# A change to a kernel

A Trainium2 kernel in raw Bass. Each change is traced through the code before it is run; then its result is given, and at the end why.

## The inputs

From the reference program:

~~~python
D_MODEL = 1024
BATCH = 1
SEQ = 512
DEPTH = 2
MLA_HEADS = 4
MLA_Q_LORA = 256
MLA_KV_LORA = 128
MLA_D_NOPE = 128
MLA_D_ROPE = 64
MLA_D_V = 128
ROPE_THETA = 10000.0
DIFF_HEADS = 4
DIFF_D_QK = 64
DIFF_D_V = 2 * DIFF_D_QK
SSD_HEADS = 16
SSD_HEAD_DIM = 64
SSD_D_INNER = SSD_HEADS * SSD_HEAD_DIM
SSD_GROUPS = 4
SSD_STATE = 128
SSD_CONV = 4
SSD_CHUNK = 128
SSD_CONV_DIM = SSD_D_INNER + 2 * SSD_GROUPS * SSD_STATE
D_MIX = MLA_HEADS * MLA_D_V + DIFF_HEADS * DIFF_D_V + SSD_D_INNER
IN_SIZES = (MLA_Q_LORA, MLA_KV_LORA, MLA_D_ROPE,
            DIFF_HEADS * 2 * DIFF_D_QK, DIFF_HEADS * 2 * DIFF_D_QK, DIFF_HEADS * DIFF_D_V,
            SSD_D_INNER, SSD_CONV_DIM, SSD_HEADS)
N_IN = sum(IN_SIZES)
MOE_GROUPS = 4
MOE_EXPERTS_PER_GROUP = 8
N_EXPERTS = MOE_GROUPS * MOE_EXPERTS_PER_GROUP
MOE_TOP_K = 2
D_EXPERT = 512
MOE_BLOCK = 128
Q_BLOCK = 128
NORM_EPS = 1e-6
SUBLN_EPS = 1e-5
kernel_name = 'hybrid_mla_diff_ssd_hmoe'
~~~

The reference program's inputs, by name, type and shape:

~~~text
x: float32 [1, 512, 1024]
c: float32 [1, 1024]
positions: int32 [1, 512]
w_ada: float32 [2, 1024, 6144]
b_ada: float32 [2, 6144]
norm1_w: float32 [2, 1024]
w_in: float32 [2, 1024, 5072]
mla_q_norm_w: float32 [2, 256]
mla_w_uq: float32 [2, 256, 768]
mla_kv_norm_w: float32 [2, 128]
mla_w_ukv: float32 [2, 128, 1024]
diff_lambda: float32 [2, 4, 64]
diff_subln_w: float32 [2, 128]
ssd_conv_w: float32 [2, 4, 2048]
ssd_conv_b: float32 [2, 2048]
ssd_dt_bias: float32 [2, 16]
ssd_a_log: float32 [2, 16]
ssd_d: float32 [2, 16]
ssd_norm_w: float32 [2, 1024]
w_out: float32 [2, 2048, 1024]
norm2_w: float32 [2, 1024]
router_w_group: float32 [2, 1024, 4]
router_b_group: float32 [2, 4]
router_w_expert: float32 [2, 1024, 32]
router_b_expert: float32 [2, 32]
exp_w_gate: float32 [2, 32, 1024, 512]
exp_w_up: float32 [2, 32, 1024, 512]
exp_w_down: float32 [2, 32, 512, 1024]
final_norm_w: float32 [1024]
~~~

## The kernel

This version passes the check below. Parts that the changes do not touch are left out, as marked.

~~~python
import math
from contextlib import ExitStack
import numpy as np
import concourse.bass as bass
from concourse import mybir
F32 = mybir.dt.float32
F32R = mybir.dt.float32r
BF16 = mybir.dt.bfloat16
I32 = mybir.dt.int32
U32 = mybir.dt.uint32
ALU = mybir.AluOpType
ACT = mybir.ActivationFunctionType
AX = mybir.AxisListType.X
P = 128
T, D, L = 512, 1024, 2
TT, KT = T // P, D // P
NH = 4
# ... lines 18 to 32 left out
V_MAX = 44
LANES_A, CAP_A, CAP_B, N_A = 64, 64, 32, 9
OUT_OF_RANGE = 1 << 14
NEXT_LAYER = 44
SMALL_CYCLES = 46
CH = 512
CHE = KT * CH
# ... lines 40 to 74 left out
def shape_constants():
# ... lines 76 to 100 left out
    lam = np.array([[0.8 - 0.6 * math.exp(-0.3 * l), 1.0 - (0.8 - 0.6 * math.exp(-0.3 * l)), l * NE * P] for l in range(L)], np.float32)
    eids = np.zeros((1, 48), np.int32)
    eids[0, NEXT_LAYER:NEXT_LAYER + L] = [min(l + 1, L - 1) for l in range(L)]
# ... lines 104 to 135 left out
CHUNKS = [("I", j) for j in range(10)] + ["U"] + [("A", j) for j in range(4, 12)] \
# ... lines 137 to 145 left out
LARGE, SMALL = 3, 3
L_HALF, L_UP, L_DOWN = 1, 2, 3
LANDED = (32, 32, 16)
S_HALF, S_UP, S_DOWN = 1, 2, 3
def hybrid_kernel(nc, x, c, positions, w_ada, b_ada, norm1_w, w_in, mla_q_norm_w, mla_w_uq, mla_kv_norm_w, mla_w_ukv,
# ... lines 151 to 154 left out
    with ExitStack() as ctx:
# ... lines 156 to 166 left out
        RING = sb("ring", [P, 2, CHE])
        OV = sb("ov", [P, 4 * CHE])
        X = sb("x_sb", [P, TT, D])
        HT = sb("ht", [P, KT, T])
        MOD = sb("mod", [P, 6, D])
        YA = sb("ya", [P, 2, NH, T])
        F = sb("f_area", [P, 6144])
        TRIG = sb("trig", [P, T])
        CON = sb("con", [P, C_N])
        IDB = sb("ident_bf", [P, P], BF16)
        CMB = sb("causal_bf", [P, P], BF16)
        GSEL = sb("group_sel", [P, 16], F32R)
        BC = sb("bc", [P, B_N])
        COLS = sb("cols", [P, R_N])
        NW2C = sb("norm2_cols", [P, KT])
        MCOL = sb("mod_cols", [P, 2 * KT])
        COND = sb("cond", [P, KT])
        SM = sb("small", [P, 832])
        WR = sb("w_router", [P, KT, NG + NE])
        PAY = sb("pay", [P, TT, 2, 4], F32R)
        TBI = sb("tables", [P, 6, V_MAX + 1], I32)
        EBC = sb("small_experts", [1, 2, V_MAX], I32)
        EID = sb("eid", [1, 48], I32)
        GIDX = sb("gidx", [P, 1], U32)
        SIDX = [sb(f"sidx{s}", [P, 1], U32) for s in range(2)]
        WIDX = [sb(f"widx{k}", [P, 1], U32) for k in range(3)]
        WROW0 = sb("first_rows", [P, 3], U32)
        SLOT = [RING[:, 0, :], RING[:, 1, :]] + [OV[:, j * CHE:(j + 1) * CHE] for j in range(4)]
        def ov(at, *shape):
            n = int(np.prod(shape))
            v = OV[:, at:at + n]
            return v if len(shape) == 1 else v.rearrange("p (a b) -> p a b", a=shape[0])
        def fa(at, *shape):
            n = int(np.prod(shape))
            v = F[:, at:at + n]
            return v if len(shape) == 1 else v.rearrange("p (a b) -> p a b", a=shape[0])
        XS, Z, BTOK, BT, CT = ov(0, TT, DI), ov(4096, TT, DI), ov(8192, TT, T), ov(10240, SG, T), ov(12288, SG, T)
        CV = [ov(14336, T), ov(14848, T)]
        SX = [ov(15360, T), ov(15872, T)]
        ST, XW, XD = fa(0, DI), fa(1024, DI), fa(2048, DI)
        MT = [fa(3072, 4, P), fa(3584, 4, P)]
        DQT, DKT = YA[:, 1], YA[:, 0]
        DVT = ov(14336, TT, T)
        CQT, CKVT, KPE, QN, QP, KN, VT = ov(0, 2, T), ov(1024, T), ov(1536, T), ov(2048, NH, T), ov(4096, NH, T), \
            ov(6144, NH, T), ov(8192, TT, T)
        PB = [ov(10240 + 512 * j, T) for j in range(4)]
        PB2 = [ov(10240 + 1024 * j, 2, T) for j in range(2)] + [fa(5120, 2, T)]
        PT = ov(12288, TT, T)
        YT1, YT2, JSS = fa(4096, 512), fa(4608, 512), fa(5120, 256)
        DTG, WDT = fa(4096, T), fa(5248, KT, 2 * SH)
        ROT = fa(3072, T)
        DIST = fa(0, TT, T)
        SQB, RSB = fa(2048, T), fa(2560, T)
        CS = [fa(3584 + 512 * m, T) for m in range(3)]
# ... lines 221 to 227 stand in the diff
        H2T, H2R = HT, [fa(4096, D), fa(5120, D), MOD[:, 1], MOD[:, 4]]
        JUNK2 = MOD[:, 0]
        SNW = MOD[:, 1]
        def rounded(name, region, first, *shape):
            return nc.alloc_sbuf_tensor_at(name, [P, *shape], F32R, offset=at[region] + 4 * first)
        def at_slot(j):
            return ("ring", j * CHE) if j < 2 else ("ov", (j - 2) * CHE)
        W_L = [rounded(f"w_low{j}", *at_slot(j), CHE) for j in range(6)]
        W_H = [rounded(f"w_high{k}", "f_area", 2048 * k, 2048) for k in range(2)]
        yaf = YA[:, :, :, :].rearrange("p a h t -> p (a h t)")
        htf = HT[:, :, :].rearrange("p k t -> p (k t)")
        HN_H, HN_L = rounded("hn_high", "ht", 0, KT, T), rounded("hn_low", "mod", 2 * D, KT, T)
        IN_H = [rounded(f"in_high{k}", "ov", 4096 + 2048 * k, 2048) for k in range(2)] + W_H[0:2]
        HF = YA[:, :, :, :].rearrange("p a h t -> p (a h) t")
        SPLIT_H = [rounded(f"tile_high{k}", *a, KT, P) for k, a in enumerate((("ov", 0), ("ya", 0), ("ov", 1024), ("ov", 2048), ("ov", 3072)))]
        SPLIT_AT = (0, 1, 0, 2, 1, 0, 2, 3, 0, 2, 3, 4)
        OUT_H = [rounded(f"out_high{k}", "ov", a, 4, CH) for k, a in enumerate((14336, 12288))]
        Y = [HT[:, 0:4], HT[:, 4:8], YA[:, 1], YA[:, 0]]
        Y_H = [rounded(f"y_high{k}", "f_area", 2048 * k, 4, T) for k in range(2)]
        Y_L = [rounded(f"y_low{k}", a, b, 4, T) for k, (a, b) in enumerate((("ht", 0), ("ht", 2048), ("ya", 2048), ("ya", 0)))]
        XG, YL, YS = MOD[:, 2], MOD[:, 4, 0:512], MOD[:, 4, 512:1024]
        XT = MOD[:, 3].rearrange("p (k t) -> p k t", k=KT)
        HL, HS = MOD[0:64, 1, 0:512], MOD[64:128, 1, 0:512]
        HLT, HST = (MOD[:, 1, a:a + 256].rearrange("p (k t) -> p k t", k=4) for a in (512, 768))
        WL, WS = MOD[0:64, 0, 768:768 + V_MAX], MOD[64:128, 0, 768:768 + V_MAX]
        G2L, G2S = fa(4096, CH), fa(4608, CH)
        SMALL_SLOTS = [RING[:, 0, :], RING[:, 1, :], SLOT[5], fa(0, CHE), htf, yaf]
        RL = [rounded(f"lanes{n}", "ht", P * n, P) for n in range(8)]
        CYCV = [rounded(f"cycles{n}", "ht", 1536 + 176 * n, 4, V_MAX) for n in range(8)]
        CB = [SLOT[s][:, a:a + 2048] for s in (2, 4) for a in (0, 2048)]
        SEL = CON[:, C_SEL:C_SEL + 1]
        ID, UU, SU, ONE = (CON[:, a:a + P] for a in (C_ID, C_U, C_SU, C_ONE))
        def sm(at, *shape):
            n = int(np.prod(shape))
            v = SM[:, at:at + n]
            if len(shape) == 2:
                v = v.rearrange("p (a b) -> p a b", a=shape[0])
            return v
        SS, MS, RS = sm(0, TT), sm(4, TT), sm(8, TT)
        DTT, ADT, ACS, NACS, EACS, DEND, ETOT, STMP = (sm(16 + 64 * k, TT, SH) for k in range(8))
        ANEG = sm(528, SH)
        MX, NB_, SE, RR = sm(544, 4), sm(548, 4), sm(552, 4), sm(556, 4)
        LAM, LT, SUBW = sm(560, 1), sm(561, 2), sm(563, 1)
        SSG, MSG, RSG = (sm(768 + 16 * k, TT, SG) for k in range(3))
        POSQ = sm(816, TT)
        LPR = F[:, 5120:5248]
        ACHL, DECAY = rounded("acs_parts", "f_area", 5120, 2 * TT * SH), rounded("decay_rows", "mod", 0, 4, P)
        ROWS = F[0:R_N, 5504:5632]
        CROW = F[0:KT, 4096:4224]
        RM, RV, RP_, RW, R1, R2, R3, R4 = (sm(576 + 4 * k, TT) for k in range(8))
# ... lines 278 to 283 left out
        EL, LM, OH1, OH2, MM = (YA[:, 1, k // 4, 128 * (k % 4):128 * (k % 4) + 128].rearrange("p (t e) -> p t e", t=TT) for k in range(5))
        KROW, KEQ = YA[0:NE, 1, 3, 256:288], YA[0:NE, 1, 3, 288:320]
        KSET = YA[0:NE, 1, 3, 320:416].rearrange("p (s e) -> p s e", s=3)
        KTHR = YA[0:NE, 1, 3, 416:464]
        KBEF = YA[0:NE, 1, 3, 464:496]
        rtf = YA[:, 0].rearrange("p h t -> p (h t)")
# ... lines 290 to 299 left out
        PS = [BANKS[:, b, :] for b in range(8)]
# ... lines 301 to 393 left out
        s_large = sem("s_large")
        s_smalls = sem("s_smalls")
# ... lines 396 to 425 left out
        s_adq = kept_sem("s_adq")
# ... lines 427 to 439 left out
        N_PAR, N_PAR2 = 16 * 7, 16 * 11
# ... lines 441 to 448 left out
            eng.wait_ge(free, k)
        def turned_out(eng, name):
            _, free, k = tr_bank(name)
            eng.wait_ge(free, k)
        def flat(v):
            return v.rearrange("p a b -> p (a b)")
        def last_group(n):
            name = CHUNKS[n]
            if name == "U":
                return s_acc, ACC[("V", 3)] + 1
            if name[0] == "A":
                return s_acc, ACC[name] + 1
            if name[0] == "O":
                return (s_ou, 2 * name[1] + 2) if name[1] < 3 else (s_o, TT)
            j = name[1]
            if j in (4, 5):
                return s_z, 4 * (j - 3)
            tile = (("X", 4 * j + 3) if j < 4 else
                    (("DV", "DQ", "DK")[j - 6], 3) if j < 9 else ("C", 3))
            return s_acc, ACC[tile] + 1
        def tiles4(bank):
            return bank[:, :].rearrange("p (k j) -> p k j", k=4)
        def out_half(buf, v):
            return buf[:, :].rearrange("p (f n) -> p f n", f=4)[:, :, (v % 2) * CH:(v % 2 + 1) * CH]
        def in_half(buf, u):
            if u >= X_UNITS:
                return buf[:, (u % 2) * 2048:(u % 2 + 1) * 2048].rearrange("p (k n) -> p k n", k=4)
            return buf[:, :].rearrange("p (k n) -> p k n", k=KT)[:, :, (u % 2) * 256:(u % 2) * 256 + 256]
        def in_place(u):
            if u >= X_UNITS:
                return IN_H[2 + u % 2][:, :].rearrange("p (k n) -> p k n", k=4)
            return IN_H[u % 2][:, :].rearrange("p (k n) -> p k n", k=KT)
        def split_tile(buf, name):
            return buf[:, :].rearrange("p (k n) -> p k n", k=KT)[:, :, name[1] * P:(name[1] + 1) * P]
        def split_slot(name):
            return chunk_slot(CHN[("I", {"DQ": 7, "DK": 8, "C": 9}[name[0]])])
        def in_slot(u):
            return chunk_slot(CHN[("I", u // 2)])
        def tile_cols(v, t):
            return v[:, t * P:(t + 1) * P]
        def every_nth(v, n, k):
            return v.rearrange("p (d k) -> p k d", k=n)[:, k, :]
        def cycle_counts(eng):
            eng.wait_ge(s_eid, 1)
            return [eng.value_load(EID[0:1, k:k + 1], min_val=2, max_val=V_MAX - 1) for k in (SMALL_CYCLES, 41)]
        @block.sync
        def _(sp):
            sp.dma_start(CON[:, :], k_const).then_inc(s_con, 16)
            sp.dma_start(CROW, c.rearrange("a (k p) -> (a k) p", p=P)).then_inc(s_con, 16)
            sp.dma_start(EID[:, :], k_eid).then_inc(s_con, 16)
# ... lines 499 to 506 stand in the diff
                                      (R_CB, 16, ssd_conv_b[layer]), (R_QN, 2, mla_q_norm_w[layer]), (R_KN, 1, mla_kv_norm_w[layer]),
                                      (R_SUB, 1, diff_subln_w[layer])):
# ... lines 509 to 515 stand in the diff
            with sp.Fori(0, L) as l:
                def rows(w, o, n):
                    return w[bass.ds(l, 1), :, o:o + n].rearrange("a (k p) n -> p (a k) n", p=P)
                def load_chunk(n):
                    name, dst, landed = CHUNKS[n], SLOT[chunk_slot(n)], s_load[chunk_slot(n)]
                    if n >= 2:
                        sp.wait_ge(*last_group(n - 2))
                    tiles = dst.rearrange("p (k n) -> p k n", k=KT)
                    if name[0] == "A":
                        sp.dma_start(tiles, rows(w_ada, name[1] * CH, CH)).then_inc(landed, 16)
                    elif name == ("I", 9):
                        for a, b, o in ((0, 448, 0), (448, 480, 416), (480, 512, 384)):
                            sp.dma_start(tiles[:, :, a:b], rows(w_in, o, b - a)).then_inc(landed, 16)
                    elif name[0] == "I":
                        sp.dma_start(tiles, rows(w_in, IN_COLS[name[1]], CH)).then_inc(landed, 16)
                    elif name == "U":
                        uq = dst[:, 0:2048].rearrange("p (k h n) -> p k h n", k=2, h=NH)
                        for k in range(2):
                            src = mla_w_uq[bass.ds(l, 1), k * P:(k + 1) * P, :].rearrange("a p (h n) -> (a p) h n", h=NH)
                            for a, b, o in ((0, 192, 0), (192, 224, 160), (224, 256, 128)):
                                sp.dma_start(uq[:, k, :, a:b], src[:, :, o:o + b - a]).then_inc(landed, 16)
                        sp.dma_start(dst[:, 2048:3072],
                                     mla_w_ukv[bass.ds(l, 1)].rearrange("a p n -> (a p) n")).then_inc(landed, 16)
                    else:
                        j = name[1]
                        sp.dma_start(dst.rearrange("p (f n) -> p f n", f=4),
                                     w_out[bass.ds(l, 1), OUT_ROWS[j] * 512:(OUT_ROWS[j] + 1) * 512, :]
                                     .rearrange("a (f p) n -> p (a f) n", p=P)).then_inc(landed, 16)
                small = [(BC[:, B_LAM:B_LAM + 256], diff_lambda[bass.ds(l, 1)].rearrange("a k d -> a (k d)").partition_broadcast(P)),
                         (WDT[:, :, :], rows(w_in, O_DT - SH, 2 * SH)),
                         (WR[:, :, 0:NG], router_w_group[bass.ds(l, 1)].rearrange("a (p k) n -> p (a k) n", p=P)),
                         (WR[:, :, NG:], router_w_expert[bass.ds(l, 1)].rearrange("a (p k) n -> p (a k) n", p=P))]
                for at, n, w in ((B_DTB, SH, ssd_dt_bias), (B_ALOG, SH, ssd_a_log), (B_D, SH, ssd_d),
                                 (B_RB, NG, router_b_group), (B_RB + NG, NE, router_b_expert), (B_LI, 3, k_lam)):
                    small.append((BC[:, at:at + n], w[bass.ds(l, 1)].partition_broadcast(P)))
                small.append((NW2C[:, :], norm2_w[bass.ds(l, 1)].rearrange("a (p k) -> p (a k)", p=P)))
                assert 16 * len(small) == N_PAR2
                load_chunk(0)
                load_chunk(1)
                for dst, src in small:
                    sp.dma_start(dst, src).then_inc(s_par2, 16)
                def load_bias(a, b):
                    sp.dma_start(MOD[:, a:b, :].rearrange("p a n -> p (a n)"),
                                 b_ada[bass.ds(l, 1), a * D:b * D].partition_broadcast(P)).then_inc(s_bada, 16)
                sp.dma_start(POSR.bitcast(I32), positions.partition_broadcast(P)).then_inc(s_pos, 16)
                for n in range(2, 4):
                    load_chunk(n)
                sp.dma_start(SNW, ssd_norm_w[bass.ds(l, 1)].partition_broadcast(P)).then_inc(s_late, 16)
                for n in range(4, NCH):
                    load_chunk(n)
                    if n == CHN[("A", 4)]:
                        load_bias(2, 6)
                def load_small_down(s, e):
                    sp.dma_start(SMALL_SLOTS[4 + s].rearrange("p (k n) -> p k n", k=4),
                                 exp_w_down[bass.ds(l, 1), bass.ds(e, 1)].rearrange("a b (p k) n -> p (a b k) n", p=P)).then_inc(s_small[4 + s], 16)
                def load_small_half(m, e, h):
                    ks = slice(4 * h, 4 * h + 4)
                    w = (exp_w_gate, exp_w_up)[m // 2][bass.ds(l, 1), bass.ds(e, 1)]
                    sp.dma_start(SMALL_SLOTS[m].rearrange("p (k n) -> p k n", k=KT)[:, ks, :],
                                 w.rearrange("a b (p k) n -> p (a b k) n", p=P)[:, ks, :]).then_inc(s_small[2 * h + m % 2], 16)
                def store_normed(t):
                    sp.wait_ge(*((s_h2, t + 1) if t < 2 else (s_xs, t - 1)))
                    sp.dma_start(h2_rows[t * P:(t + 1) * P, :], H2R[t]).then_inc(s_h2st, 16)
                store_normed(0)
                sp.wait_ge(s_o, TT)
                sp.dma_start(routing(0, R_ALL), k_route).then_inc(s_route, 16)
                store_normed(1)
                store_normed(2)
                store_normed(3)
                for h in range(2):
                    for m in range(4):
                        load_small_half(m, 1 + m % 2, h)
                sp.wait_ge(s_tab, 1)
                for s in range(2):
                    load_small_down(s, 1 + s)
                sp.wait_ge(s_tab, 2)
                both, total = (sp.value_load(EID[0:1, k:k + 1], min_val=1, max_val=V_MAX - 1) for k in (42, 43))
                def load_smalls(i, sets):
                    e = [sp.value_load(EBC[0:1, s, bass.ds(i + 1, 1)], min_val=0, max_val=NE - 1) for s in sets]
                    for h, unit in enumerate((S_HALF, S_UP)):
                        sp.wait_ge(s_smalls, i * SMALL + unit)
                        for m in (0, 2):
                            for s in sets:
                                load_small_half(m + s, e[s], h)
                    sp.wait_ge(s_smalls, i * SMALL + S_DOWN)
                    for s in sets:
                        load_small_down(s, e[s])
                def no_more(s, loaded):
                    for k, each in ((s, 32), (2 + s, 32), (4 + s, 16)):
                        sp.wait_ge(s_small[k], loaded * each + each)
                        sp.sem_inc(s_small[k], each * V_MAX)
                with sp.Fori(0, both) as i:
                    load_smalls(i, (0, 1))
# ... lines 609 to 625 stand in the diff
                sp.sem_inc(s_end, 1)
                sp.wait_ge(s_end, l * 5 + 5)
                sp.sem_inc(s_tick, 1)
                numbers = sorted(q.num for q in layer_sems)
                firsts = [n for n in numbers if n - 1 not in numbers]
                lasts = [n for n in numbers if n + 1 not in numbers]
                for a, b in zip(firsts, lasts):
                    sp.sem_clear(range(a, b + 1))
                sp.sem_inc(s_clr, 1)
            sp.dma_start(MOD[:, 0], final_norm_w.rearrange("(a d) -> a d", a=1).partition_broadcast(P)).then_inc(s_fw, 16)
            for t in range(TT):
                sp.wait_ge(s_fout, t + 1)
                sp.dma_start(out[0, t * P:(t + 1) * P, :], X[:, t, :]).then_inc(s_fst, 16)
            sp.wait_ge(s_fst, 16 * TT)
            for q in s_ada:
                sp.wait_ge(q, 16 * (L + 1))
            sp.wait_ge(s_par, N_PAR * (L + 1))
        @block.gpsimd
        def _(pool):
            pool.wait_ge(s_con, 80)
            half = CON[:, C_HALF:C_HALF + 1]
            half_matrix_rows = [w.rearrange("l e (p h k) n -> (l e p h) (k n)", p=P, h=2) for w in (exp_w_gate, exp_w_up)]
            down_rows = exp_w_down.rearrange("l e (p k) n -> (l e p) (k n)", p=P)
            half_rows = expert_rows.rearrange("t (h n) -> (t h) n", h=2)
            def rstd(dst, src, n, done):
                pool.tensor_tensor(dst, src, half.broadcast_to([P, n]), ALU.pow).then_inc(done, 1)
            for t in range(TT):
                pool.wait_ge(s_msx, t + 1)
                rstd(RS[:, t:t + 1], MS[:, t:t + 1], 1, s_rsx)
            with pool.Fori(0, L) as l:
                for cc in range(TT):
                    pool.wait_ge(s_msg, cc + 1)
                    rstd(RSG[:, cc, :], MSG[:, cc, :], SG, s_rsg)
                def load_large_half(h, rows):
                    for k in range(2):
                        pool.indirect_dma_start(SLOT[2 + k][:, h * 2048:(h + 1) * 2048], None, half_matrix_rows[k],
                                                bass.IndirectOffsetOnAxis(ap=rows, axis=0),
                                                bounds_check=2 * L * NE * P - 1, oob_is_err=False).then_inc(s_wa[h], 16)
                def load_large_down(rows):
                    pool.indirect_dma_start(SLOT[4], None, down_rows, bass.IndirectOffsetOnAxis(ap=rows, axis=0),
                                            bounds_check=L * NE * P - 1, oob_is_err=False).then_inc(s_wa[2], 16)
                pool.wait_ge(s_lam, 2)
                pool.wait_ge(s_ya, 2 * NH)
                for h in range(2):
                    load_large_half(h, WROW0[:, 1 + h:2 + h])
                load_large_down(WROW0[:, 0:1])
                for t in range(TT):
                    pool.wait_ge(s_ms, t + 1)
                    rstd(RS[:, t:t + 1], MS[:, t:t + 1], 1, s_rs)
                pool.wait_ge(s_xr, TT)
# ... lines 676 to 678 left out
                def gather(rows):
                    pool.indirect_dma_start(XG, None, h2_rows, bass.IndirectOffsetOnAxis(ap=rows, axis=0),
# ... lines 681 to 686 left out
                smalls, more = cycle_counts(pool)
# ... lines 688 to 690 left out
                def next_column(dst, c, i, k, ahead=1):
                    pool.tensor_copy(dst, TBI[:, c, bass.ds(i + ahead, 1)].bitcast(U32)).then_inc(s_pch, 1)
                    after(s_pch, i * 4 + (1 + k))
                def next_matrices(i):
                    for h, unit in enumerate((L_HALF, L_UP)):
                        after(s_large, i * LARGE + unit)
# ... lines 697 to 702 left out
                def next_down(i):
                    after(s_large, i * LARGE + L_DOWN)
                    next_column(WIDX[2][:, :], 1, i, 4)
                    load_large_down(WIDX[2][:, 0:1])
                def next_slots(s, i):
                    after(s_sd[s], i * 16)
                    pool.tensor_copy(SIDX[s][:, :], TBI[:, 2 + s, bass.ds(i, 1)].bitcast(U32)).then_inc(s_slot[s], 1)
                def store(s, done, i):
                    after(done, i + 2)
                    after(s_slot[s], i + 1)
                    pool.indirect_dma_start(half_rows, bass.IndirectOffsetOnAxis(ap=SIDX[s][:, 0:1], axis=0), (YL, YS)[s], None,
# ... lines 714 to 730 left out
                with pool.Fori(1, smalls) as i:
                    cycle(i, False, True, True)
                with pool.Fori(smalls, more) as i:
                    cycle(i, False, False, True)
                cycle(more, False, False, False)
                after(s_gd, more * 16 + 32)
                for q, each in zip(s_wa, LANDED):
                    after(q, more * each + each)
                after(s_sd[1], smalls * 16)
                after(s_sd[0], more * 16 + 16)
# ... lines 741 to 750 left out
        def _(act):
            act.wait_ge(s_pro, 1)
            act.activation(COND[:, :], PS[2][:, 0:KT], ACT.Silu).then_inc(s_proa, 1)
            def quarters_ahead(before):
                for j in range(4):
                    act.wait_ge(s_adq, before + (j + 1))
                    act.activation(ADS[j], PS[ADA_BANK[j]][:, :], ACT.Copy).then_inc(s_adc, 1)
# ... lines 758 to 769 left out
            for l in range(L):
# ... lines 771 to 788 left out
                def in_high(u):
# ... lines 790 to 798 left out
                    act.activation(in_place(u), in_half(SLOT[in_slot(u)], u), ACT.Copy).then_inc(s_inh, 1)
# ... lines 800 to 848 left out
                def tile_high(name):
# ... lines 850 to 856 left out
                    act.activation(SPLIT_H[SPLIT_AT[n]][:, :, :], split_tile(SLOT[split_slot(name)], name), ACT.Copy).then_inc(s_inh, 1)
# ... lines 858 to 912 left out
                def filled(name):
# ... lines 914 to 926 left out
                    elif kind == "Y":
                        bank, free, _ = acc_ready(name)
                        act.activation(HT[:, 4 * (m % 2):4 * (m % 2) + 4, m // 2 * P:(m // 2 + 1) * P], tiles4(bank), ACT.Copy).then_inc(free, 1)
# ... lines 930 to 938 left out
                def out_high(v):
# ... lines 940 to 944 left out
                    act.activation(OUT_H[v % 2][:, :, :], out_half(SLOT[n % 2], v), ACT.Copy).then_inc(s_wh, 1)
# ... lines 946 to 997 left out
                def large(i):
                    act.wait_ge(s_large, i * LARGE + L_UP)
# ... lines 1000 to 1002 left out
                def small(i):
                    act.wait_ge(s_smalls, i * SMALL + S_UP)
# ... lines 1005 to 1007 left out
                smalls, more = cycle_counts(act)
                with act.Fori(0, smalls) as i:
                    large(i)
                    small(i)
                with act.Fori(smalls, more) as i:
                    large(i)
                large(more)
# ... lines 1015 to 1024 left out
        def _(dve):
# ... lines 1026 to 1058 left out
            def modulation_columns(copied, order):
                dve.wait_ge(s_adc, copied)
# ... lines 1061 to 1070 left out
            for l in range(L):
# ... lines 1072 to 1086 left out
                def in_low(u):
                    dve.wait_ge(s_inh, u + 1)
                    dve.tensor_tensor(in_half(W_L[in_slot(u)], u), in_half(SLOT[in_slot(u)], u), in_place(u).bitcast(F32),
# ... lines 1090 to 1173 left out
                def tile_low(name):
                    n, slot = SPLIT[name], split_slot(name)
                    dve.wait_ge(s_inh, 2 * X_UNITS - 4 + n + 1)
                    dve.tensor_tensor(split_tile(W_L[slot], name), split_tile(SLOT[slot], name),
                                      SPLIT_H[SPLIT_AT[n]][:, :, :].bitcast(F32), ALU.subtract).then_inc(s_inl, 1)
                for cc in range(TT):
# ... lines 1180 to 1185 left out
                    for g in range(SG):
# ... lines 1187 to 1194 left out
                        hf, hs = g // 2, slice(8 * (g // 2), 8 * (g // 2) + 8)
                        cols = slice(512 * hf, 512 * hf + 512)
# ... lines 1197 to 1292 left out
                def out_low(v):
                    slot = CHN[("O", v // 2)] % 2
                    dve.wait_ge(s_wh, v + 1)
                    dve.tensor_tensor(out_half(W_L[slot], v), out_half(SLOT[slot], v), OUT_H[v % 2][:, :, :].bitcast(F32), ALU.subtract).then_inc(s_wl, 1)
                for u in range(UNITS_A + 4):
# ... lines 1298 to 1303 left out
                    if norm_at(u - 1):
                        h = (u - 9) // 4
                        dve.wait_ge(s_rst, h + 1)
                        signal(dve.scalar_tensor_tensor(YA[:, 1, h, :], PS[7][:, :], SUBW, RSB, ALU.mult, ALU.mult), s_ya)
# ... lines 1308 to 1325 left out
                    if values_at(u) and u >= 22:
                        h = (u - 22) // 4
                        dve.wait_ge(s_pv, NH + h + 1)
                        signal(dve.tensor_copy(YA[:, 0, h, :], PS[7][:, :]), s_ya)
# ... lines 1330 to 1339 left out
                def residual(t):
                    dve.wait_ge(s_o, t + 1)
                    for q in range(2):
                        cols = slice(q * CH, (q + 1) * CH)
# ... lines 1344 to 1429 left out
                dve.tensor_copy(EID[0:1, SMALL_CYCLES:SMALL_CYCLES + 1], small)
                dve.tensor_scalar(EID[0:1, 43:44], small, -1.0, None, ALU.add)
                link(dve.tensor_scalar(EID[0:1, 42:43], both, -1.0, None, ALU.add))
                link(dve.tensor_scalar(LMX[0:1, :], blocks(0), -2.0, small, ALU.add, ALU.max))
                signal(dve.tensor_scalar(EID[0:1, 41:42], LMX[0:1, :], 1.0, None, ALU.add), s_eid)
# ... lines 1435 to 1453 left out
                chosen = YA[:, 1, 0, 256:512].rearrange("p (s n) -> p s n", s=2)
                picks = [YA[:, 1, 2, 256:512], YA[:, 1, 3, 0:256]]
# ... lines 1456 to 1496 left out
                smalls, more = cycle_counts(dve)
# ... lines 1498 to 1504 left out
                def gated(i, q, done, up, w, h):
                    dve.wait_ge(q, i + 1)
                    dve.scalar_tensor_tensor(h, up, w[:, bass.ds(i, 1)], h, ALU.mult, ALU.mult).then_inc(done, 1)
                def large_out(i):
                    dve.wait_ge(s_slot[0], i + 1)
                    dve.wait_ge(s_large, i * LARGE + L_DOWN)
                    dve.tensor_tensor(YL, PS[3][:, :], G2L, ALU.mult).then_inc(s_yea, 1)
                def small_out(i):
                    dve.wait_ge(s_slot[1], i + 1)
                    dve.wait_ge(s_smalls, i * SMALL + S_DOWN)
# ... lines 1515 to 1517 left out
                for h in range(2):
                    cols = MOD[:, 5, h * CH:(h + 1) * CH]
                    dve.tensor_copy(G2L[64 * h:64 * h + 64, :], cols[64 * h:64 * h + 64, :])
                    for s in range(2):
                        rows = slice(64 * s + 32 * h, 64 * s + 32 * h + 32)
                        ins = dve.tensor_copy(G2S[rows, :], cols[rows, :])
                link(ins)
                with dve.Fori(0, smalls) as i:
                    gated(i, s_gs, s_ha, PS[2][0:64, :], WL, HL)
                    gated(i, s_gsb, s_hb, PS[5][64:128, :], WS, HS)
                    turned_rows(i + 2)
                    large_out(i)
                    small_out(i)
                with dve.Fori(smalls, more) as i:
                    gated(i, s_gs, s_ha, PS[2][0:64, :], WL, HL)
                    turned_rows(i + 2)
                    large_out(i)
                gated(more, s_gs, s_ha, PS[2][0:64, :], WL, HL)
                large_out(more)
                dve.sem_inc(s_end, 1)
                dve.wait_ge(s_clr, l + 1)
                dve.sem_inc(s_tick, 1)
                after_clear = [links_before]
                def in_order(ins):
                    after_clear[0] += 1
                    ins.then_inc(s_prov, 1)
                    dve.wait_ge(s_prov, l * (TT + 2) + after_clear[0])
                for t in range(TT):
                    dve.wait_ge(s_cmb[t], l * 16 + 16)
                    in_order(dve.tensor_tensor(CB[t][:, 0:D], CB[t][:, 0:D], CB[t][:, D:2 * D], ALU.add))
                    dve.tensor_tensor(X[:, t, :], X[:, t, :], CB[t][:, 0:D], ALU.add).then_inc(s_res, 1)
                    if t == 0:
                        modulation_columns(l * 5 + 10, in_order)
                    else:
                        mean_ahead(t - 1, l * TT + TT)
                for t in range(TT):
                    normed_ahead(t, l * TT + TT)
                    if t == 0:
                        mean_ahead(TT - 1, l * TT + TT)
            dve.wait_ge(s_fw, 16)
            dve.wait_ge(s_hr, L * TT + TT)
            for t in range(TT):
                dve.tensor_tensor(X[:, t, :], HR[t], MOD[:, 0], ALU.mult).then_inc(s_fout, 1)
        @block.tensor
        def _(pe):
            pe.wait_ge(s_con, 80)
            pe.transpose(PS[2][:, 0:KT], CROW, ID[0:KT, 0:KT]).then_inc(s_pro, 1)
            pe.wait_ge(s_proa, 1)
            ln = dict(start=True, stop=True)
            def groups_of_four(bank, slot):
                w = slot.rearrange("p (k n) -> p k n", k=KT)
                for k in range(KT):
                    g = k % 4
                    ins = pe.matmul(bank[32 * g:32 * g + 32, :], COND[:, k:k + 1].broadcast_to([P, 32]), w[:, k, :],
                                    start=(k < 4), stop=(k >= 4), tile_position=(0, 32 * g))
                return ins
# ... lines 1574 to 1584 stand in the diff
                    for b in range(4):
                        ins = pe.matmul(PS[4][:, 4 * j + b:4 * j + b + 1], ADS[j][:, b * P:(b + 1) * P], SEL, **ln)
                ins.then_inc(s_adm, 1)
# ... lines 1588 to 1594 stand in the diff
                    if k >= 2:
                        pe.wait_ge(free, k - 1)
                    return bank
                def begin_tr(name):
                    bank, free, k = tr_bank(name)
                    if k >= 2:
                        pe.wait_ge(free, k - 1)
                    return bank
                def chunk(name):
                    n = CHN[name]
                    pe.wait_ge(s_load[chunk_slot(n)], slot_count(n))
                    return SLOT[chunk_slot(n)]
                def tile_of(v, t):
                    return v[:, t * P:(t + 1) * P]
                def turn(bank, blocks, done):
                    for j, v in enumerate(blocks):
                        ins = pe.transpose(bank[:, j * P:(j + 1) * P], v, ID)
                    ins.then_inc(done, 1)
                def ada(j):
                    slot = chunk(("A", j))
                    groups_of_four(begin(("A", j)), slot).then_inc(s_acc, 1)
                def ada_sum(j):
                    bank = begin(("B", j))
                    pe.wait_ge(s_mrow, j - 3)
                    pe.matmul(bank[:, :], SEL.broadcast_to([P, P]), APS[j % 2], **ln).then_inc(s_acc, 1)
                def project(name, lhs, rhs):
                    bank = begin(name)
                    n = len(lhs)
                    for k in range(n):
                        ins = pe.matmul(bank[:, :], lhs[k], rhs[k], start=(k == 0), stop=(k == n - 1))
                    ins.then_inc(s_acc, 1)
                def in_token(name, j, t):
                    w = chunk(("I", j)).rearrange("p (k n) -> p k n", k=KT)
                    project(name, [tile_of(HF[:, k, :], t) for k in range(KT)], [w[:, k, :] for k in range(KT)])
                def turn_normed(t, k):
                    return pe.transpose(tile_of(PS[k], t), tile_of(HR[t], k), ID)
                for t in range(TT):
                    pe.wait_ge(s_hr, l * TT + (t + 1))
                    pe.sem_inc(s_tick, 1)
                    if t < TT - 1:
                        for k in H_ORDER[:-1]:
                            turn_normed(t, k)
                    else:
                        pe.wait_ge(s_mc, 1)
                        for before in range(TT - 1):
                            turn_normed(before, H_ORDER[-1])
                        for k in H_ORDER:
                            turn_normed(t, k).then_inc(s_hk, 1)
                def token_major(m):
                    bank = begin_tr(("T", m))
# ... lines 1645 to 1715 left out
                def ssd_group(cc, g):
# ... lines 1717 to 1724 left out
                    half = slice((g % 2) * 256, (g % 2) * 256 + 256)
                    cols = slice(g * 256, g * 256 + 256)
# ... lines 1727 to 1788 left out
                def diff_scores(u):
# ... lines 1790 to 1792 left out
                    for m in range(2):
                        b, rows = 2 * (u % 2) + m, slice(64 * m, 64 * m + 64)
# ... lines 1795 to 1978 left out
                smalls, more = cycle_counts(pe)
                w_large = [SLOT[2 + k].rearrange("p (k n) -> p k n", k=(KT, KT, 4)[k]) for k in range(3)]
# ... lines 1981 to 1987 left out
                def large_up(i, h):
# ... lines 1989 to 1995 left out
                    ins.then_inc(s_large, 1)
# ... lines 1997 to 2002 left out
                def large_down(i):
# ... lines 2004 to 2009 left out
                                            start=(d == 0), stop=(d == 3), tile_position=(0, 64 * g))
                    ins.then_inc(s_large, 1)
                def small_up(i, h):
                    for s in range(2):
                        pe.wait_ge(s_small[2 * h + s], i * 32 + 32)
                    for d in range(4 * h, 4 * h + 4):
                        for g in range(4):
                            w = (gates, ups)[g // 2][g % 2]
                            ins = pe.matmul(PS[5][32 * g:32 * g + 32, :], XT[:, d, 64 + 32 * (g % 2):96 + 32 * (g % 2)], w[:, d, :],
                                            start=(d == 0), stop=(d == KT - 1), tile_position=(0, 32 * g))
                    ins.then_inc(s_smalls, 1)
                def small_turn(i):
                    pe.wait_ge(s_hb, i + 1)
                    pe.sem_inc(s_tick, 1)
                    for k in range(4):
                        ins = pe.transpose(PS[6][:, 64 * k:64 * k + 64], every_nth(HS, 4, k), ID[64:128, 64:128])
                    ins.then_inc(s_htb, 1)
                def small_down(i):
                    pe.wait_ge(s_htbe, i + 1)
                    pe.wait_ge(s_yeb, i + 1)
                    for m in (4, 5):
                        pe.wait_ge(s_small[m], i * 16 + 16)
                    for d in range(4):
                        for g in range(4):
                            w = downs[g // 2][:, d, (g % 2) * CH:(g % 2 + 1) * CH]
                            ins = pe.matmul(PS[7][32 * g:32 * g + 32, :], HST[:, d, 32 * (g // 2):32 * (g // 2) + 32], w,
                                            start=(d == 0), stop=(d == 3), tile_position=(0, 32 * g))
                    ins.then_inc(s_smalls, 1)
                def full_cycle(i):
                    large_up(i, 0)
                    large_up(i, 1)
                    small_up(i, 0)
                    large_turn(i)
                    small_up(i, 1)
                    turn_rows(i * 16 + 32)
                    large_down(i)
                    small_turn(i)
                    small_down(i)
                def large_cycle(i, ahead):
                    large_up(i, 0)
                    large_up(i, 1)
                    if ahead:
                        turn_rows(i * 16 + 32)
                    large_turn(i)
                    large_down(i)
                keep_busy(PS[2], 10)
                turn_rows(16)
                keep_busy(PS[2], 6)
                with pe.Fori(0, smalls) as i:
                    full_cycle(i)
                with pe.Fori(smalls, more) as i:
# ... lines 2061 to 2067 stand in the diff
INS = ["x", "c", "positions", "w_ada", "b_ada", "norm1_w", "w_in", "mla_q_norm_w", "mla_w_uq", "mla_kv_norm_w", "mla_w_ukv",
       "diff_lambda", "diff_subln_w", "ssd_conv_w", "ssd_conv_b", "ssd_dt_bias", "ssd_a_log", "ssd_d", "ssd_norm_w",
       "w_out", "norm2_w", "router_w_group", "router_b_group", "router_w_expert", "router_b_expert",
       "exp_w_gate", "exp_w_up", "exp_w_down", "final_norm_w"]
def kernel(**inputs):
    import concourse.bacc as bacc
    from concourse.bass_utils import run_bass_kernel_spmd
    nc = bacc.Bacc("TRN2", target_bir_lowering=False, num_devices=1)
    arrays = {f"in_{name}": np.ascontiguousarray(inputs[name]) for name in INS}
    arrays.update({f"in_{name}": a for name, a in shape_constants().items()})
    args = [nc.dram_tensor(n, a.shape, mybir.dt.from_np(a.dtype), kind="ExternalInput").ap() for n, a in arrays.items()]
    out = nc.dram_tensor("out", (1, T, D), F32, kind="ExternalOutput").ap()
    h2_rows = nc.dram_tensor("h2_rows", (T, D), F32, kind="Internal").ap()
    expert_rows = nc.dram_tensor("expert_rows", (2 * T, D), F32, kind="Internal").ap()
    slot_table = nc.dram_tensor("slot_table", (P * NB_MAX, 4), I32, kind="Internal").ap()
    hybrid_kernel(nc, *args, out, h2_rows, expert_rows, slot_table)
    r = run_bass_kernel_spmd(nc, [arrays], core_ids=[0])
    return r.results[0]["out"]
~~~

## The check

Each version is built for the chip and then run in the instruction-level simulator with its race detector on. The run must end, and the outputs must be finite and agree with the reference within bounds. A version can fail by a data race, a semaphore race, a deadlock, NaN or inf, wrong values, a read of memory that it has not written, or a refusal by the build. The simulator fills memory that was never written with NaN and refuses most reads of bytes that still belong to an earlier tile.

## Change 1, to the kernel above

~~~diff
--- before.py
+++ after.py
@@ -221,7 +221,8 @@
         POSR = fa(5632, T)
         ADS = [MOD[:, 2 + j // 2, (j % 2) * CH:(j % 2 + 1) * CH] for j in range(4)]
         ADA_BANK = (0, 1, 5, 6)
-        ADA_PLACE = [SLOT[5], HT[:, :, :].rearrange("p k t -> p (k t)"), YA[:, :, :, :].rearrange("p a h t -> p (a h t)"), SLOT[3]]
+        ADA_FIRST, ADA_NEXT = ([YA[:, :, :, :].rearrange("p a h t -> p (a h t)"), v, SLOT[5], HT[:, :, :].rearrange("p k t -> p (k t)")]
+                               for v in (SLOT[3], fa(0, CHE)))
         APS = [fa(4096, CH), fa(4608, CH)]
         HR = [fa(0, D), fa(1024, D), fa(2048, D), fa(4096, D)]
         JUNK1 = fa(3072, D)
@@ -499,8 +500,8 @@
             sp.dma_start(PAY[:, :, :, :].bitcast(F32).rearrange("p t s w -> p (t s w)"), k_pay).then_inc(s_con, 16)
             sp.dma_start(SM[:, 304:816].bitcast(I32), positions.partition_broadcast(P)).then_inc(s_con, 16)
             sp.dma_start(X[:, :, :], x.rearrange("a (t p) d -> p (a t) d", p=P)).then_inc(s_x0, 16)
-            def load_ada(layer, j):
-                sp.dma_start(ADA_PLACE[j].rearrange("p (k n) -> p k n", k=KT),
+            def load_ada(layer, j, places):
+                sp.dma_start(places[j].rearrange("p (k n) -> p k n", k=KT),
                              w_ada[layer, :, j * CH:(j + 1) * CH].rearrange("a (k p) n -> p (a k) n", p=P)).then_inc(s_ada[j], 16)
             def load_rows(layer):
                 for first, n, src in ((R_NW1, 8, norm1_w[layer]), (R_BADA, 16, b_ada[layer, 0:2 * D]),
@@ -509,7 +510,7 @@
                     sp.dma_start(ROWS[first:first + n, :], src.rearrange("a (m p) -> (a m) p", p=P)).then_inc(s_par, 16)
                 sp.dma_start(ROWS[R_CW:R_CW + 64, :], ssd_conv_w[layer].rearrange("a k (m p) -> (a k m) p", p=P)).then_inc(s_par, 16)
             for j in range(4):
-                load_ada(slice(0, 1), j)
+                load_ada(slice(0, 1), j, ADA_FIRST)
                 if j == 1:
                     load_rows(slice(0, 1))
             sp.wait_ge(s_prod, 1)
@@ -609,17 +610,16 @@
                 no_more(1, both)
                 with sp.Fori(both, total) as i:
                     load_smalls(i, (0,))
+                following = sp.value_load(EID[0:1, bass.ds(l + NEXT_LAYER, 1)], min_val=0, max_val=L - 1)
+                for j in range(2):
+                    load_ada(bass.ds(following, 1), j, ADA_NEXT)
                 no_more(0, total)
                 smalls, more = cycle_counts(sp)
-                following = sp.value_load(EID[0:1, bass.ds(l + NEXT_LAYER, 1)], min_val=0, max_val=L - 1)
+                sp.wait_ge(s_smalls, total * SMALL + S_UP)
+                load_ada(bass.ds(following, 1), 2, ADA_NEXT)
+                load_rows(bass.ds(following, 1))
                 sp.wait_ge(s_smalls, smalls * SMALL)
-                load_ada(bass.ds(following, 1), 0)
-                load_rows(bass.ds(following, 1))
-                sp.wait_ge(s_large, more * LARGE)
-                load_ada(bass.ds(following, 1), 1)
-                load_ada(bass.ds(following, 1), 2)
-                sp.wait_ge(s_large, more * LARGE + L_UP)
-                load_ada(bass.ds(following, 1), 3)
+                load_ada(bass.ds(following, 1), 3, ADA_NEXT)
                 sp.wait_ge(s_all, 1)
                 for t in range(TT):
                     sp.dma_start(CB[t], expert_rows[t * 2 * P:(t + 1) * 2 * P, :].rearrange("(p s) d -> p (s d)", s=2)).then_inc(s_cmb[t], 16)
@@ -1574,11 +1574,11 @@
             def keep_busy(bank, n):
                 for _ in range(n):
                     pe.matmul(bank[:, :], IDB[:, :], CMB[:, :].rearrange("p (a l) -> p a l", a=1).broadcast_to([P, 4, P]), **ln)
-            def modulation_ahead(landed, copied, rows_landed):
+            def modulation_ahead(landed, copied, rows_landed, places):
                 for j in range(4):
                     pe.wait_ge(s_ada[j], landed)
                     pe.sem_inc(s_tick, 1)
-                    groups_of_four(PS[ADA_BANK[j]], ADA_PLACE[j]).then_inc(s_adq, 1)
+                    groups_of_four(PS[ADA_BANK[j]], places[j]).then_inc(s_adq, 1)
                 for j in range(4):
                     pe.wait_ge(s_adc, copied + (j + 1))
                     pe.sem_inc(s_tick, 1)
@@ -1588,7 +1588,7 @@
                 pe.wait_ge(s_par, rows_landed)
                 pe.sem_inc(s_tick, 1)
                 pe.transpose(PS[4][:, 128:128 + R_N], ROWS, ID[0:R_N, 0:R_N]).then_inc(s_adm, 1)
-            modulation_ahead(16, 0, N_PAR)
+            modulation_ahead(16, 0, N_PAR, ADA_FIRST)
             with pe.Fori(0, L) as l:
                 def begin(name):
                     bank, free, k = acc_bank(name)
@@ -2061,7 +2061,7 @@
                     large_cycle(i, True)
                 large_cycle(more, False)
                 pe.sem_inc(s_end, 1)
-                modulation_ahead(l * 16 + 32, l * 5 + 5, l * N_PAR + 2 * N_PAR)
+                modulation_ahead(l * 16 + 32, l * 5 + 5, l * N_PAR + 2 * N_PAR, ADA_NEXT)
                 pe.wait_ge(s_clr, l + 1)
                 pe.sem_inc(s_tick, 1)
                 keep_busy(PS[3], 36)
~~~

### Trace

1. The diff, hunk by hunk.
- Views: `ADA_PLACE` (SLOT[5], HT, YA, SLOT[3]) becomes `ADA_FIRST` (YA, SLOT[3], SLOT[5], HT) and `ADA_NEXT` (YA, `fa(0, CHE)`, SLOT[5], HT).
- `load_ada` takes `places`; the semaphore stays `s_ada[j]`.
- Prologue loads use `ADA_FIRST`.
- Layer tail on sync: `following` is read earlier. Loads 0 and 1 (YA, F) are issued between the `(both, total)` loop and `no_more(0, total)`. Load 2 (SLOT[5]) and `load_rows` follow `s_smalls >= total*SMALL + S_UP`. Load 3 (HT) follows `s_smalls >= smalls*SMALL`. Both `s_large` waits go.
- `modulation_ahead` takes `places`; its two calls pass FIRST and NEXT. Banks 0, 1, 5, 6 and 4 are unchanged.

2. Sizes. KT = 8 and CH = 512, so CHE = 4096. YA is 2*4*512 = 4096 floats, HT is 8*512 = 4096, and `fa(0, CHE)` is F floats 0 to 4095 of 6144. All rearrange to [P, 8, 512]. No buffer is added, so space does not change.

3. Prologue. Does a first load collide with another input? `CROW` is F 4096:4224 and `ROWS` is F 5504:5632. `ADA_FIRST` does not use F. Load 1 in SLOT[3], load 2 in SLOT[5], and YA and HT are the same four buffers as before in a different order. PE waits `s_ada[j] >= 16` and reads `places[j]`, the same list as the writer. Closed.

4. `following` moved up. It reads EID column 44 + l. The printed DVE writes touch columns 41, 42, 43 and 46, and 44:46 come from `k_eid` with width L = 2, so columns 44 and 45 are constant. Closed by `eids[0, NEXT_LAYER:NEXT_LAYER + L]`.

5. Who used YA and F before loads 0 and 1? `SMALL_SLOTS = [RING[:, 0, :], RING[:, 1, :], SLOT[5], fa(0, CHE), htf, yaf]`. `load_small_half(m + s, ...)` gives set 0 its gate in RING 0 and up in SLOT[5]. Set 1 has its gate in RING 1 and up in F 0:4096. `load_small_down` puts set 0 in HT and set 1 in YA. Thus loads 0 and 1 overwrite exactly set 1's down and up matrices.

6. What are the cycle numbers? EID 46 = small, EID 43 = small - 1, EID 42 = both - 1. PE runs `full_cycle(i)` for i = 0 to smalls - 1, which is 0 to `total` in the sync engine's terms. With small = 5 and both = 3 as an example: PE cycles are 0 to 4, sync has `both` = 2 and `total` = 4.
- Sync trips 0 and 1 load both sets for cycles 1 and 2, after waits on `s_smalls` for cycle i.
- `no_more(1, 2)` waits that set 1's loads have landed and adds `each * V_MAX` to their semaphores.
- Trips 2 and 3 load set 0 for cycles 3 and 4. The last wait is `s_smalls >= 3*3 + 3 = 12`: cycle 3 is done.
- Loads 0 and 1 are then issued with nothing further awaited.

7. Does PE still read set 1 in cycle 4? `small_up` has no branch: `for g in range(4)`, `w = (gates, ups)[g // 2][g % 2]`, so g = 3 takes the set 1 up matrix. `small_down` has `downs[g // 2]`, so g = 2 and 3 take the set 1 down matrix. The definitions of `gates`, `ups` and `downs` are left out, but the loads, the waits `s_small[2 * h + s]` and `for m in (4, 5)` pair these with SMALL_SLOTS. After `no_more`, the waits on s_small[1], [3] and [5] pass from the large increment, so PE reads stale set 1 matrices in every cycle after `both`, the final one included. Those reads are what the increment allows for.

8. Is anything ordering cycle `total`'s reads against the new writes? Cycle 4's up reads of F finish at `s_smalls` = 4*3 + 2 = 14, and its down reads of YA at 15. Sync has waited only for 12. The wait for 14, `sp.wait_ge(s_smalls, total * SMALL + S_UP)`, stands after loads 0 and 1 in program order. The wait for 15, `sp.wait_ge(s_smalls, smalls * SMALL)`, is later still. Nor does PE wait on `s_ada[0]` or `s_ada[1]` before cycle 4. It does so only in `modulation_ahead`, after all cycles. So the pair DMA write and PE read is unordered in either direction, for both buffers.

9. Could the value of `both` help? With `both` < `total` the second loop ends with trip total - 1. The last consumption waits are those of that trip, for cycle total - 1. `no_more` waits for landing, `s_small[k] >= loaded*each + each`, not for use. The data-dependent value of `both` does not change the race.

10. Is the overlap likely to be real in time? Load 0 is issued once cycle total - 1 has ended and set 0's last loads are issued. PE must still wait for set 0's gate and up matrices, and for the down matrix issued just before, then run its matmuls. The Trainium skill's DMA page states that nothing orders DMAs across the 16 engines and that the completion semaphore is the author's only ordering; queue position of the down load therefore protects nothing.

11. Would the values be harmed? If both < total, set 1 output rows of those cycles are presumably discarded or weighted by nothing; the deciding lines are left out. The race exists either way.

12. Load 2 into SLOT[5]: set 0's last up matrix is read in `small_up(total, 1)`, whose increment reaches total*3 + 2. The wait is exactly that. Closed. Load 3 into HT: set 0's down matrix is read in `small_down(total)`, reaching smalls*3. Closed.

13. `load_rows` into F 5504:5632: G2L and G2S end at F 5119, and `H2R[1]` = `fa(5120, D)` was the source of a store; its completion guard before the gathers is left out, and these rows load only after the final small up. No new conflict follows from the printed lines.

14. Reads of NEXT by PE, then reuse of F as HR. DVE's `modulation_columns(l * 5 + 10, ...)` waits on `s_adc`, which follows the ACT copies after PE's `s_adq`; `normed_ahead`, which would touch HR in F, comes after it. CB uses SLOT[2] and SLOT[4], not any NEXT place. Dropping the `s_large` waits loses nothing there: SLOT[3] is no longer a target, and CB loads remain behind `s_all`.

15. Deadlock: the moved loads need no semaphore, and the wait for total*3 + 2 needs from sync set 0 loads already issued and set 1 increments already made. `no_more(0, total)` waits for landed loads. No cycle.

16. Weighing. The moved loads 0 and 1 write YA and F while the last small cycle on PE still reads both as set 1's down and up matrices, with no wait between. This holds on every routing and for each layer. Wrong values would be a consequence only if set 1 output rows of those cycles are used, and they rank behind the race. The forecast is a data race on the YA or F region.

Verdict before the run: it fails with a data race (chance of passing: 7 in 100).

### Result

The version failed with a data race.

~~~text
RaceCondition: Single-core race (core 0)
READ(f_area) without proper synchronization with prior op WRITE(f_area) that updates s_ada1 to 32, but this READ only waited on s_ada1 >= 16. The prior op is SDMA packets on HWDGE queue of SP (qSPDynamicHW) engines 0,1,2,3,4,5,6,7,8,9,10,11,12,13,14,15 (#183 on engine 0).
Prior Instruction I-574 :  SP DMACopy out=[dt.float32@f_area_set:[[6144, 128], [512, 8], [1, 512]], R64[SP_bcreg0_lo:SP_bcreg0_hi]] in=[dt.float32@in_w_ada_set:R[SP_tmp_572][[6144, 128], [786432, 8], [1, 512]], R64[SP_bcreg0_lo:SP_bcreg0_hi]] queue=qSPDynamicHW mode=Copy oob_is_err=True cce_op=AluOpType.bypass single_packet=False ant_dge_precooked=True  update:S[s_ada1]+=16
Current Instruction I-8444 :  PE Matmult out=[dt.float32@banks_set+395776:[[4096, 32], [1, 512]]] in=[dt.float32@f_area_set:[[6144, 128], [1, 512]], dt.float32@mod_set+3168:[[6144, 128], [1, 32]]] start_tensor_calc=True stop_tensor_calc=False tile_size=(128, 32) tile_position=(0, 96) 
  Fil
~~~

## Trying a fix

Steps 5 to 8 found it: the message's write I-574 is load 1 on `s_ada1` into `fa(0, CHE)`; the read I-8444 at tile position (0, 96) is `small_up`'s g = 3. Load 0 has the same slip against `small_down` in YA. Both need the final cycle's waits.

~~~diff
--- before.py
+++ after.py
@@ -612,13 +612,13 @@
                     load_smalls(i, (0,))
                 following = sp.value_load(EID[0:1, bass.ds(l + NEXT_LAYER, 1)], min_val=0, max_val=L - 1)
-                for j in range(2):
-                    load_ada(bass.ds(following, 1), j, ADA_NEXT)
                 no_more(0, total)
                 smalls, more = cycle_counts(sp)
                 sp.wait_ge(s_smalls, total * SMALL + S_UP)
-                load_ada(bass.ds(following, 1), 2, ADA_NEXT)
+                for j in (1, 2):
+                    load_ada(bass.ds(following, 1), j, ADA_NEXT)
                 load_rows(bass.ds(following, 1))
                 sp.wait_ge(s_smalls, smalls * SMALL)
-                load_ada(bass.ds(following, 1), 3, ADA_NEXT)
+                for j in (0, 3):
+                    load_ada(bass.ds(following, 1), j, ADA_NEXT)
                 sp.wait_ge(s_all, 1)
                 for t in range(TT):
~~~

The wait for `total * SMALL + S_UP` now covers the last reads of F and SLOT[5], and `smalls * SMALL` those of YA and HT, so all four loads still precede the large tail's end. Counts on `s_ada` and `s_par` stay the same, and no space is added. The remaining risk is a left-out ACT or DVE line that uses F 0:4096 before the modulation matmuls have read it; `s_adc` likely orders that. Chance of passing: 84 in 100.

The patched version passed the check.

The pass confirms that the awaited counts order loads 1 and 0 behind set 1's last reads; the patched version was not run on a chip. It cures the fault and gives up issuing these two loads before the final small cycle. The forecast's "all four loads still precede the large tail's end" is too strong: they no longer wait for that tail, but nothing orders them before it. Its remark on `s_adc` guessed at left-out ACT and DVE lines.

## Why change 1 failed

The deciding rule, from code and message: a refill must be ordered after the last read of the bytes it overwrites, even when that read takes stale data. Before the change F was no target of `load_ada`, and the load into YA stood behind `smalls * SMALL`. Chip harm is unclear: set 1's matrices are already stale, and whether the rows made from them are discarded lies in left-out lines.

The trace in hindsight. Step 8 decided it, on the slot map of step 5. The message confirms the F pair; it does not name the YA pair, which the patched version also orders.

Step 8 is false where it says that PE does not wait on `s_ada[0]` or `s_ada[1]` before cycle 4, and does so "only in `modulation_ahead`, after all cycles". The call `modulation_ahead(16, 0, N_PAR, ADA_FIRST)` stands before the layer loop and waits for 16, the count in the message. The wait for 32 comes after the cycles, so the finding stands.

The pass of the patched version closes, for the simulator, the early load of SLOT[5] in step 12, the rows load in step 13 and the dropped `s_large` waits in step 14. Step 11 guessed at left-out lines, and step 16's claim about when values suffer leans on it; step 13 also rested partly on left-out lines.

To carry over. When a prefetch is moved ahead of a wait or given another buffer, find the last read of the bytes it overwrites, under any name and including unconditional reads of stale data, and see that a wait before the load is issued orders the load after that read.
